# A change to a kernel

A Trainium2 kernel in raw Bass. Each change is traced through the code before it is run; then its result is given, and at the end why.

## The inputs

From the reference program:

~~~python
D_MODEL = 1024
BATCH = 1
SEQ = 512
DEPTH = 2
HEAD_DIM = 64
N_A_LAYERS = DEPTH // 2
N_B_LAYERS = DEPTH - N_A_LAYERS
FOX_HEADS = D_MODEL // HEAD_DIM
SWA_Q_HEADS = D_MODEL // HEAD_DIM
SWA_KV_HEADS = SWA_Q_HEADS // 8
SWA_GROUP = SWA_Q_HEADS // SWA_KV_HEADS
WINDOW = 128
Q_BLOCK = 128
D_FF = 4 * D_MODEL
N_BUCKETS = 32
REL_MAX_DIST = 128
NORM_EPS = 1e-6
kernel_name = "yoco_fox_swa_sink_hybrid"
_drawn_inputs = setup_inputs
def setup_inputs(seed: int = 0) -> dict:
    key = jax.random.key(seed)
    ks = jax.random.split(key, 20)
    f32 = jnp.float32
    hw = FOX_HEADS * HEAD_DIM
    qw = SWA_Q_HEADS * HEAD_DIM
    kvw = SWA_KV_HEADS * HEAD_DIM
    def nrm(k, shape, fan_in):
        return jax.random.normal(k, shape, f32) * (fan_in ** -0.5)
    def gain(k, shape):
        return 1.0 + 0.05 * jax.random.normal(k, shape, f32)
    return {
        "x": jax.random.normal(ks[0], (BATCH, SEQ, D_MODEL), f32),
        "g_attn": gain(ks[1], (DEPTH, D_MODEL)),
        "g_mlp": gain(ks[2], (DEPTH, D_MODEL)),
        "w_in_a": nrm(ks[3], (N_A_LAYERS, D_MODEL, 3 * hw + FOX_HEADS), D_MODEL),
        "b_f": 3.0 + 0.5 * jax.random.normal(ks[4], (N_A_LAYERS, FOX_HEADS), f32),
        "gq_a": gain(ks[5], (N_A_LAYERS, HEAD_DIM)),
        "gk_a": gain(ks[6], (N_A_LAYERS, HEAD_DIM)),
        "w_out_a": nrm(ks[7], (N_A_LAYERS, hw, D_MODEL), hw),
        "g_kv": gain(ks[8], (D_MODEL,)),
        "w_kv": nrm(ks[9], (D_MODEL, 2 * kvw), D_MODEL),
        "gk_b": gain(ks[10], (HEAD_DIM,)),
        "w_q_b": nrm(ks[11], (N_B_LAYERS, D_MODEL, qw), D_MODEL),
        "gq_b": gain(ks[12], (N_B_LAYERS, HEAD_DIM)),
        "sinks": 0.5 * jax.random.normal(ks[13], (N_B_LAYERS, SWA_Q_HEADS), f32),
        "rel_bias": 0.2 * jax.random.normal(ks[14], (N_BUCKETS, SWA_Q_HEADS), f32),
        "w_out_b": nrm(ks[15], (N_B_LAYERS, qw, D_MODEL), qw),
        "w_up": nrm(ks[16], (DEPTH, D_MODEL, D_FF), D_MODEL),
        "w_down": nrm(ks[17], (DEPTH, D_FF, D_MODEL), D_FF),
    }
def setup_inputs(seed=0):
    import zlib
    import numpy as np
    out = dict(_drawn_inputs(seed))
    spreads = {}
    factors = {'gq_a': 3.57,
     'gk_a': 3.5,
     'g_kv': 5.081,
     'gk_b': 8.0,
     'gq_b': 8.0,
     'sinks': 64.0,
     'rel_bias': 3.375}
    for name, (base, spread) in spreads.items():
        noise = np.random.default_rng([zlib.crc32(name.encode()), seed]).standard_normal(out[name].shape)
        drawn = base * np.exp(spread * noise) if base else spread * noise
        out[name] = __import__('jax').numpy.asarray(drawn.astype(out[name].dtype))
    for name, factor in factors.items():
        out[name] = (out[name] * factor).astype(out[name].dtype)
    return out
~~~

## The kernel

This version passes the check below. Parts that the changes do not touch are left out, as marked.

~~~python
from contextlib import ExitStack
import numpy as np
import concourse.bass as bass
from concourse import mybir
ALU = mybir.AluOpType
ACT = mybir.ActivationFunctionType
F32 = mybir.dt.float32
F32R = mybir.dt.float32r
AX_X = mybir.AxisListType.X
P = 128
D = 1024
T = 512
HD = 64
HEADS = 16
PAIRS = HEADS // 2
F = 4 * D
KC = D // P
TB = T // P
FH = F // 2 // P
WINDOW = 128
# ... lines 21 to 31 left out
U_Q = 49
N_UNITS = 89
FILL_V, FILL_ATTN0, FILL_OUT_A, FILL_MLP0, FILL_KV, FILL_Q, FILL_OUT_B, FILL_MLP1 = range(8)
# ... lines 35 to 60 left out
def build(nc, x, g_attn, g_mlp, w_in_a, b_f, gq_a, gk_a, w_out_a, g_kv, w_kv, gk_b,
          w_q_b, gq_b, sinks, rel_bias, w_out_b, w_up, w_down, consts, out):
    with ExitStack() as ctx:
# ... lines 64 to 75 left out
        def sem(name):
            return ctx.enter_context(nc.semaphore(name))
# ... lines 78 to 88 left out
        qkn = sb("qkn", [P, 2, T])
# ... lines 90 to 99 left out
        sinkb = sb("sinkb", [P, HEADS])
        nsink = sb("nsink", [P, HEADS])
        nm = sb("nm", [P, 2, TB])
        rel = sb("rel", [P, HEADS])
        v_rst = sb("v_rst", [P, TB])
        area = cursor[0]
        KB = 1024
        o_t = at("o_t", [P, KC, T], F32, area + 78 * KB)
        hank = at("hank", [P, HEADS, 2 * WINDOW], F32, area + 78 * KB)
# ... lines 109 to 118 left out
        ext_sb = at("ext_sb", [HEADS, 384], F32, area + 46 * KB)
        v_all = at("v_all", [P, PAIRS, TB, P], F32, area)
# ... lines 121 to 125 left out
        pick = at("pick", [64, HEADS], F32, area + 76 * KB)
# ... lines 127 to 134 left out
        hk_hi = at("hk_hi", [P, HEADS, 2 * WINDOW], F32R, area)
        hk_lo = at("hk_lo", [P, HEADS, 2 * WINDOW], F32R, area + 16 * KB)
# ... lines 137 to 141 left out
        q_raw = at("q_raw", [P, 2, T], F32, area + 34 * KB)
# ... lines 143 to 145 left out
        kd_hi = at("kd_hi", [P, 2, T], F32R, area + 65 * KB)
# ... lines 147 to 153 left out
        ext = nc.dram_tensor("ext", [HEADS, 384], F32, kind="Internal").ap()
# ... lines 155 to 203 left out
        fox_v_ready = sem("fox_v_ready")
        ones_ready = sem("ones_ready")
        fox_max_scores_done = sem("fox_max_scores_done")
        fox_max_ready = sem("fox_max_ready")
        fox_diag_ready = sem("fox_diag_ready")
        fox_scores_done = sem("fox_scores_done")
        fox_probs_ready = sem("fox_probs_ready")
        fox_out_done = sem("fox_out_done")
        fox_recip_step = sem("fox_recip_step")
        fox_recip_refined = sem("fox_recip_refined")
        fox_out_stored = sem("fox_out_stored")
        hankel_hi_ready = sem("hankel_hi_ready")
        hankel_lo_ready = sem("hankel_lo_ready")
        kv_chunk_used = sem("kv_chunk_used")
        swa_raw_ready = sem("swa_raw_ready")
        v_turned = sem("v_turned")
        v_t_ready = sem("v_t_ready")
        swa_squared = sem("swa_squared")
        swa_squares_split = sem("swa_squares_split")
        swa_summed = sem("swa_summed")
        swa_ln_step = sem("swa_ln_step")
# ... lines 225 to 230 stand in the diff
        swa_max_scores_done = sem("swa_max_scores_done")
        swa_max_found = sem("swa_max_found")
        swa_max_ready = sem("swa_max_ready")
        swa_diag_ready = sem("swa_diag_ready")
        swa_scores_done = sem("swa_scores_done")
        swa_sinks_done = sem("swa_sinks_done")
        swa_sinks_ready = sem("swa_sinks_ready")
        swa_probs_ready = sem("swa_probs_ready")
        swa_out_done = sem("swa_out_done")
        swa_den_ready = sem("swa_den_ready")
        swa_recip_step = sem("swa_recip_step")
        swa_recip_refined = sem("swa_recip_refined")
        swa_v_ready = sem("swa_v_ready")
        swa_out_stored = sem("swa_out_stored")
        u_ready = sem("u_ready")
        r_made = sem("r_made")
        r_hi_ready = sem("r_hi_ready")
        r_lo_ready = sem("r_lo_ready")
        fin_ready = sem("fin_ready")
        fin_turned = sem("fin_turned")
        out_copied = sem("out_copied")
        out_stored = [sem("out_stored0"), sem("out_stored1")]
        def after(eng, s, count):
            if not (isinstance(count, int) and count <= 0):
# ... lines 255 to 260 left out
        def _(sp):
# ... lines 262 to 269 left out
            for v in range(4):
# ... lines 271 to 276 left out
                if v == 1:
# ... lines 278 to 285 left out
                    sp.dma_start(bf[0:HEADS, :], b_f[0].rearrange("(h o) -> h o", o=1)).then_inc(wf_landed, 16)
                    sp.dma_start(wf[:, :, 0:HEADS], w_in[:, :, 3 * D:3 * D + HEADS]).then_inc(wf_landed, 16)
# ... lines 288 to 292 left out
            with sp.Fori(0, PAIRS // 2) as i:
# ... lines 294 to 301 left out
            def load_mlp(d):
                layer, half = d // 2, d % 2
                up = w_up[layer].rearrange("(k p) n -> p k n", p=P)
                with sp.Fori(0, 4) as i:
                    for j in range(2):
                        u = U_UP[d] + j
                        load(u + 2 * i, u % 2, up[:, :, bass.ds(i * 512 + 256 * j + half * (F // 2), 256)], k=KC)
                down = w_down[layer, half * (F // 2):(half + 1) * (F // 2), :].rearrange("(k p) n -> p k n", p=P)
# ... lines 310 to 317 left out
            hank_src = bass.AP(ext.tensor, 0, [[1, P], [384, HEADS], [1, 2 * WINDOW]])
            sp.dma_start(hank[:], hank_src).then_inc(hank_landed, 16)
# ... lines 320 to 322 left out
            for v in range(4):
                load(U_Q + v, (U_Q + v) % 2, wq[:, :, 256 * v:256 * v + 256], k=KC)
# ... lines 325 to 334 left out
        def _(pool):
            nc.gpsimd.memset(wf[:], 0.0).then_inc(wf_zero, 1)
            def low(u, s):
                pool.wait_ge(w_hi_ready, u + 1)
                for q in range(4):
                    c = slice(q * UNIT // 4, (q + 1) * UNIT // 4)
                    ins = nc.gpsimd.tensor_tensor(w_lo[:, s, c], stage[:, s, c], w_hi[:, s, c].bitcast(F32),
                                                  ALU.subtract)
                ins.then_inc(w_lo_ready, 1)
            def low_squares(lo, hi, t, ready, count, split):
                pool.wait_ge(ready, count)
                nc.gpsimd.tensor_tensor(lo[:], sqt[:, t, :], hi[:].bitcast(F32), ALU.subtract).then_inc(split, 1)
            def fox_squares(i, t):
                low_squares(fox_sq_lo, fox_sq_hi, t, fox_squared, 2 * i + t + 1, fox_squares_split)
            with pool.Fori(0, U_PAIR // 2 + 1) as i:
                low(2 * i, 0)
                low(2 * i + 1, 1)
            def fox_step(i, s):
                fox_squares(i, 0)
                low(U_PAIR + i + 1, s)
                fox_squares(i, 1)
            fox_step(1, 0)
            with pool.Fori(1, PAIRS // 2) as t:
                fox_step(2 * t, 1)
                fox_step(2 * t + 1, 0)
            low(U_PAIR + PAIRS + 1, 1)
            with pool.Fori((U_PAIR + PAIRS + 2) // 2, (U_Q + 1) // 2) as i:
# ... lines 362 to 379 stand in the diff
            with pool.Fori((u + 1) // 2, N_UNITS // 2) as i:
                low(2 * i, 0)
                low(2 * i + 1, 1)
            low(N_UNITS - 1, 0)
        @block.scalar
        def _(act):
            def split(count, u, s):
                act.wait_ge(landed[s], 16 * count)
                after(act, w_used, u - 1)
                nc.scalar.activation(w_hi[:, s, :], stage[:, s, :], ACT.Copy).then_inc(w_hi_ready, 1)
            act.preload_act_table_set("natural_log_exp_and_others")
            act.dma_start(g_in[:], g_attn.rearrange("l (k p) -> (l k) p", p=P)).then_inc(gain_landed, 16)
            def norm_square(q, h_base, c, slot):
                act.wait_ge(h_written, h_base + c + 1)
                after(act, norm_accumulated, 9 * q + c if not (q == 0 and isinstance(c, int) and c < 2) else 0)
                src = hT[:, bass.ds(c, 1), :].rearrange("p a n -> p (a n)")
                nc.scalar.activation(sqt[:, slot, :], src, ACT.Square).then_inc(norm_squared, 1)
            def norm_rstd(q):
                act.wait_ge(norm_summed, q + 1)
                nc.scalar.activation(rst[:, 0, :], ps[:, 7, :], ACT.Ln, bias=EPS).then_inc(norm_ln_step, 1)
# ... lines 400 to 420 left out
            for c in range(KC):
                h_hi(FILL_V, 0, c)
                if 2 <= c < 6:
                    if c == 2:
                        act.wait_ge(landed[1], 16)
                    quarter = slice((c - 2) * UNIT // 4, (c - 1) * UNIT // 4)
                    ins = nc.scalar.activation(w_hi[:, 1, quarter], stage[:, 1, quarter], ACT.Copy)
# ... lines 428 to 449 left out
            def fox_square(i, t):
# ... lines 451 to 455 left out
                nc.scalar.activation(raw[:, t, :], ps[:, t, :], ACT.Copy)
                ins = nc.scalar.activation(sqt[:, t, :], ps[:, t, :], ACT.Square)
                if not (isinstance(i, int) and i == 0):
# ... lines 459 to 468 left out
            def fox_hi(i):
                act.wait_ge(fox_normed, 2 * i + 2)
                for e in range(2):
                    after(act, fox_scores_done, 2 * i - 1 + e)
                    own = slice(64 * e, 64 * e + 64)
                    nc.scalar.activation(qk_hi[own, :, e, :], qkn[own], ACT.Copy).then_inc(fox_hi_ready, 1)
            def fox_cross(i):
                for e in range(2):
                    own, other = slice(64 * e, 64 * e + 64), slice(64 - 64 * e, 128 - 64 * e)
                    nc.scalar.activation(qk_x[own, 0, e, :], qkn[own, 0, :], ACT.Copy)
                    nc.scalar.activation(qk_x[other, 1, e, :], qkn[own, 1, :], ACT.Copy).then_inc(fox_cross_ready, 1)
# ... lines 480 to 494 left out
            def fox_den(j):
                for e in range(2):
                    act.wait_ge(fox_out_done, 2 * j + e + 1)
                    own, other = slice(64 * e, 64 * e + 64), slice(64 - 64 * e, 128 - 64 * e)
                    after(act, fox_out_stored, 2 * j)
                    ins = nc.scalar.activation(ct[own, 3, :], ps[other, 4 + 3 * e, :], ACT.Copy)
# ... lines 501 to 503 left out
            def fox_step(i, landed_count, s):
                fox_square(i, 0)
                split(landed_count, U_PAIR + i + 1, s)
                if isinstance(i, int) and i == 1:
                    fox_cross(0)
                fox_rstd(i, 0)
                if isinstance(i, int) and i == 7:
                    for c in range(5):
                        out_hi(0, fox_out_stored, c)
# ... lines 513 to 519 left out
            def out_hi(which, ready, c):
                act.wait_ge(ready, 2 * c + 2)
                nc.scalar.activation(o_hi[which][:, c, :], o_t[:, c, :], ACT.Copy).then_inc(xn_hi_ready, 1)
# ... lines 523 to 536 left out
            out_hi(0, fox_out_stored, 5)
            fox_exp(7, 1)
            out_hi(0, fox_out_stored, 6)
            fox_den(7)
            act.wait_ge(fox_v_ready, PAIRS)
            out_hi(0, fox_out_stored, KC - 1)
# ... lines 543 to 553 left out
            def mlp_up(d):
                def unit(i, s, count):
                    split(count, U_UP[d] + i + 2, (U_UP[d] + s) % 2)
                    act.wait_ge(u_ready, 8 * d + i + 1)
                    nc.scalar.activation(r_hi[:, bass.ds(2 * i, 2), :], qkn[:], ACT.Square, scale=0.5
# ... lines 559 to 590 left out
            def swa_rstd(m):
                act.wait_ge(swa_summed, m + 1)
                after(act, swa_normed, m)
# ... lines 594 to 598 left out
            def swa_hi(i):
                act.wait_ge(swa_normed, i + 2)
                after(act, swa_scores_done, TB * i)
                for e in range(2):
                    own = slice(64 * e, 64 * e + 64)
                    ins = nc.scalar.activation(q_hl[own, e, :], qkn[own, 0, :], ACT.Copy)
                ins.then_inc(swa_hi_ready, 1)
            def swa_exp(j, kb):
                act.wait_ge(swa_scores_done, TB * j + kb + 1)
                after(act, swa_out_done, 2 * j)
                n = 2 * P if kb < TB - 1 else P
                nc.scalar.activation(swa_p[:, :, 2 * P * kb:2 * P * kb + n],
                                     ps[:, 2 + kb, 0:2 * n].rearrange("p (e n) -> p e n", e=2), ACT.Exp
                                     ).then_inc(swa_probs_ready, 1)
            def swa_sink(j, e):
                act.wait_ge(swa_sinks_done, 2 * j + e + 1)
                after(act, swa_den_ready, 2 * j)
                nc.scalar.activation(psink[e][:], ps[:, 2 + e, :], ACT.Exp, bias=sinkb[:, 2 * j + e:2 * j + e + 1]
                                     ).then_inc(swa_sinks_ready, 1)
            def swa_probs(j):
                for kb in range(TB):
                    swa_exp(j, kb)
                for e in range(2):
                    swa_sink(j, e)
            def swa_rec(j):
                act.wait_ge(swa_den_ready, 2 * j + 2)
                after(act, swa_out_stored, 2 * j)
                reciprocal(q_rec[:], qkn[:, 1, :], swa_recip_step, j)
# ... lines 627 to 662 stand in the diff
            out_hi(1, swa_out_stored, 7)
            out_units(1, 3, FILL_MLP1, 32)
            mlp_up(2)
            split_units(U_DOWN[2] + 2, 8)
            mlp_up(3)
            for n in range(KC):
                if n + 2 < KC:
                    u = U_DOWN[3] + n + 2
                    split(u // 2 + SLOT, u, u % 2)
                if n >= 1:
                    turn_out = n - 1
                    act.wait_ge(fin_turned, turn_out + 1)
                    after(act, out_stored[turn_out % 2], 16 * (turn_out // 2))
                    nc.scalar.activation(out_sb[:, turn_out % 2], ps[:, 6 + turn_out % 2, :].rearrange(
                        "p (b n) -> p b n", b=TB), ACT.Copy).then_inc(out_copied, 1)
            act.wait_ge(fin_turned, KC)
            act.wait_ge(out_stored[1], 16 * (KC // 2 - 1))
            nc.scalar.activation(out_sb[:, 1], ps[:, 7, :].rearrange("p (b n) -> p b n", b=TB),
                                 ACT.Copy).then_inc(out_copied, 1)
        @block.vector
        def _(dve):
# ... lines 684 to 712 left out
            def out_lo(which, fill, c):
                dve.wait_ge(xn_hi_ready, KC * fill + c + 1)
                V.tensor_tensor(o_lo[which][:, c, :], o_t[:, c, :], o_hi[which][:, c, :].bitcast(F32),
                                ALU.subtract).then_inc(xn_ready, 1)
# ... lines 717 to 725 left out
            V.tensor_tensor(ext_sb[:], ps[0:HEADS, 6, 0:384], ctemp[0:HEADS, C_NEG - C_TEMP:C_NEG - C_TEMP + 384],
# ... lines 727 to 741 left out
            for dst, src in ((ident_r, ident), (blk_r, blk), (anti_r, C_ANTI), (ones_r, C_ONES), (maskA_r, C_MASKA), (maskT_r, C_MASKT)):
                if isinstance(src, int):
                    src = ctemp[:, src - C_TEMP:src - C_TEMP + P]
                V.tensor_copy(dst[:], src)
            V.tensor_tensor(pick[:], ident[0:64, 0:HEADS], ident[0:64, 32:32 + HEADS], ALU.add)
# ... lines 747 to 750 left out
            def v_out(v):
                dve.wait_ge(w_used, U_V + v + 1)
                bank = V_BANKS[v]
                for half in range(2):
                    src = ps[:, bank:bank + 2, :].rearrange("p a (b n) -> p (a b) n", b=2)[:, :, half * P:(half + 1) * P]
                    ins = V.tensor_tensor(v_all[:, 2 * v + half], src, v_rst[:, :, None].to_broadcast([P, TB, P]), ALU.mult)
# ... lines 757 to 766 left out
            for e in range(2):
                rows = slice(64 - 64 * e, 128 - 64 * e)
# ... lines 769 to 796 left out
            def fox_norm(i, t):
# ... lines 798 to 800 left out
                V.scalar_tensor_tensor(out=qkn[:, t, :], in0=raw[:, t, :], scalar=half_gains[:, t:t + 1],
                                       in1=rst[:, t, :], op0=ALU.mult, op1=ALU.mult).then_inc(fox_normed, 1)
            def fox_lo(i):
                for e in range(2):
                    dve.wait_ge(fox_hi_ready, 2 * i + e + 1)
                    own, other = slice(64 * e, 64 * e + 64), slice(64 - 64 * e, 128 - 64 * e)
                    V.tensor_tensor(qk_x[other, 0, e, :], qkn[own, 0, :], qk_hi[own, 0, e, :].bitcast(F32), ALU.subtract)
                    V.tensor_tensor(qk_x[own, 1, e, :], qkn[own, 1, :], qk_hi[own, 1, e, :].bitcast(F32),
# ... lines 809 to 828 left out
            def fox_out(j):
                dve.wait_ge(fox_recip_step, 2 * j + 2)
                reciprocal(ct[:, 2, :], ct[:, 3, :], fox_recip_refined, j)
                for e in range(2):
                    own = slice(64 * e, 64 * e + 64)
                    dst = o_t[own, bass.ds(j, 1), :].rearrange("p a n -> p (a n)")
                    V.tensor_tensor(dst, ps[own, 4 + 3 * e, :], ct[own, 2, :], ALU.mult).then_inc(fox_out_stored, 1)
            def fox_step(i):
                fox_max(i - 1)
                fox_norm(i, 0)
                if isinstance(i, int) and i == 7:
                    for c in range(5):
                        out_lo(0, FILL_OUT_A, c)
# ... lines 842 to 858 left out
            for c in range(5, KC - 1):
                out_lo(0, FILL_OUT_A, c)
            fox_out(7)
            out_lo(0, FILL_OUT_A, KC - 1)
# ... lines 863 to 876 left out
            def mlp_up(d):
                scale = rst[:, 0:1, :].to_broadcast([P, 2, T])
                with dve.Fori(0, 4) as t:
                    for j in range(2):
                        i = 2 * t + j
                        dve.wait_ge(w_used, U_UP[d] + i + 1)
                        V.scalar_tensor_tensor(out=qkn[:], in0=ps[:, 2 * j:2 * j + 2, :], scalar=0.0, in1=scale,
                                               op0=ALU.max, op1=ALU.mult).then_inc(u_ready, 1)
                        dve.wait_ge(u_ready, 8 * d + i + 1)
                        V.scalar_tensor_tensor(out=sqt[:], in0=qkn[:], scalar=0.25, in1=qkn[:], op0=ALU.mult,
# ... lines 887 to 892 left out
            def mlp_down(d, q=None, fill=None):
                if q is not None:
                    acc_zero()
                with dve.Fori(0, 4) as t:
                    for j in range(2):
                        dve.wait_ge(w_used, U_DOWN[d] + 2 * t + j + 1)
                        add_chunk(4 + j, 2 * t + j)
                        if q is not None:
# ... lines 901 to 903 left out
            mlp_up(0)
            mlp_down(0)
            mlp_up(1)
            mlp_down(1, 2, FILL_KV)
            for c in range(2):
                h_lo(FILL_Q, c)
            norm_refine(2)
            for c in range(2, 5):
                h_lo(FILL_Q, c)
            def swa_raw(m, bank, dst):
                V.tensor_tensor(dst, ps[:, bank, :], rst[:, 0, :], ALU.mult).then_inc(swa_raw_ready, 1)
            def swa_query_raw(i):
                if i % 2 == 0:
                    dve.wait_ge(swa_q_projected, i // 2 + 1)
                else:
                    dve.wait_ge(w_used, U_Q + i // 2 + 1)
                swa_raw(i + 1, Q_BANKS[i], q_raw[:, i % 2, :])
            def swa_norm(m, raw, dst, gain):
                dve.wait_ge(swa_rstd_ready, m + 1)
                newton(sqt[:, 0, :], ps[:, 1, :], q_rst[:], swa_rstd_refined, 2 * m + 2)
# ... lines 924 to 930 stand in the diff
                    ins = V.tensor_tensor(q_hl[other, e, :], qkn[own, 0, :], q_hl[own, e, :].bitcast(F32), ALU.subtract)
                ins.then_inc(swa_lo_ready, 1)
            dve.wait_ge(w_used, U_KV + 1)
            swa_raw(0, 1, qkn[:, 1, :])
            for c in range(5, KC):
# ... lines 936 to 958 stand in the diff
                    after(dve, swa_diag_ready, 2 * j - 1 + e)
                    b = 2 + 2 * e
                    V.tensor_reduce(nm[:, e, 1:3], ps[:, b, :].rearrange("p (b n) -> p b n", b=2), AX_X, ALU.max,
                                    negate=True)
                    V.tensor_reduce(nm[:, e, 3:4], ps[:, b + 1, 0:256], AX_X, ALU.max, negate=True)
                    V.tensor_reduce(nm[:, e, 0:1], ps[:, b + 1, 256:384], AX_X, ALU.max, negate=True).then_inc(swa_max_found, 1)
                    dve.wait_ge(swa_max_found, 2 * j + e + 1)
                    V.tensor_scalar(nm[:, e, :], nm[:, e, :], nsink[:, bass.ds(2 * j + e, 1)], None,
                                    ALU.min).then_inc(swa_max_ready, 1)
                    dve.wait_ge(swa_max_ready, 2 * j + e + 1)
                    after(dve, swa_sinks_done, 2 * j - 1 + e)
                    V.tensor_tensor(swa_diag[:, e, :].rearrange("p (b n) -> p b n", b=TB),
# ... lines 971 to 976 stand in the diff
                    own, other = slice(64 * e, 64 * e + 64), slice(64 - 64 * e, 128 - 64 * e)
                    V.tensor_tensor(qkn[own, 1, :], ps[other, 6 + e, :], psink[e][other, :], ALU.add).then_inc(swa_den_ready, 1)
            def swa_out(j):
                dve.wait_ge(swa_recip_step, 2 * j + 2)
                reciprocal(q_rec[:], qkn[:, 1, :], swa_recip_refined, j)
                for e in range(2):
                    own = slice(64 * e, 64 * e + 64)
                    V.tensor_tensor(o_t[own, j, :], ps[own, 6 + e, :], q_rec[own, :], ALU.mult).then_inc(swa_out_stored, 1)
            for j in range(PAIRS - 1):
                swa_max(j)
                if j:
                    swa_out(j - 1)
# ... lines 989 to 1002 stand in the diff
            out_lo(1, FILL_OUT_B, KC - 1)
            add_out(1, 3, FILL_MLP1)
            mlp_up(2)
            mlp_down(2)
            mlp_up(3)
            for n in range(KC):
                dve.wait_ge(w_used, U_DOWN[3] + n + 1)
                after(dve, fin_turned, n - 1)
                V.tensor_tensor(qkn[:, n % 2, :], hT[:, n, :], ps[:, 4 + n % 2, :], ALU.add).then_inc(fin_ready, 1)
        @block.tensor
        def _(pe):
            mm = nc.tensor.matmul
            def three(out_, st_hi, st_lo, mv_hi, mv_lo, start, stop):
                mm(out_, st_hi, mv_hi, start=start, stop=False)
                mm(out_, st_hi, mv_lo, start=False, stop=False)
                return mm(out_, st_lo, mv_hi, start=False, stop=stop)
            pe.wait_ge(consts_landed, 16)
            pe.wait_ge(gain_landed, 16)
            nc.tensor.transpose(ps[:, 7, 0:16], g_in[:], ident[0:16, 0:16]).then_inc(gains_turned, 1)
            for b in range(TB):
# ... lines 1023 to 1033 left out
            for v in range(4):
# ... lines 1035 to 1041 left out
                for k in range(KC):
                    if v == 0:
                        pe.wait_ge(xn_ready, k + 1)
                    if (v, k) == (1, 5):
                        pe.wait_ge(ctemp_landed, 16)
                        pe.wait_ge(small_landed, 16 * 8)
                        mm(ps[0:HEADS, 6, 0:384], rel[0:N_BUCKETS, :],
# ... lines 1049 to 1057 left out
                        nc.tensor.transpose(ps[:, 6, 0:28], g_in2[:], ident[0:28, 0:28]).then_inc(gains_turned, 1)
                    for b in range(TB):
                        o = ps[:, V_BANKS[v] + b // 2, 256 * (b % 2):256 * (b % 2) + 256]
                        xs = slice(b * P, (b + 1) * P)
                        ins = three(o, xn_hi[:, k, xs], xn_lo[:, k, xs], wh[:, k, :], wl[:, k, :],
                                    k == 0 and b % 2 == 0, k == KC - 1 and b % 2 == 1)
                    if v == 3 and k < KC - 1:
                        ins.then_inc(v_chunk_used, 1)
                ins.then_inc(w_used, 1)
            pe.wait_ge(wf_split, 2)
            pe.wait_ge(constants_ready, 3)
            for k in range(KC):
                pe.wait_ge(xn_ready, KC * FILL_ATTN0 + k + 1)
                ins = three(ps[:, 6, :], wf_hi[:, k, :], wf_lo[:, k, :], xn_hi[:, k, :], xn_lo[:, k, :],
                            k == 0, k == KC - 1)
            ins.then_inc(gate_projected, 1)
            pe.wait_ge(v_stored, 4)
            def proj_pair(i, s, t, sum_before=None):
                if t == 0:
                    pe.wait_ge(w_lo_ready, U_PAIR + i + 1)
                after(pe, fox_rstd_refined, 4 * i - 3 + 2 * t)
# ... lines 1079 to 1085 stand in the diff
            def fox_sum(i, t):
                if isinstance(i, int) and i == 0:
                    pe.wait_ge(fox_squared, t + 1)
                    mm(ps[:, t, :], blk, sqt[:, t, :], start=True, stop=True).then_inc(fox_summed, 1)
                else:
                    pe.wait_ge(fox_squares_split, 2 * i + t - 1)
                    mm(ps[:, t, :], blk_r[:], fox_sq_hi[:], start=True, stop=False)
                    mm(ps[:, t, :], blk_r[:], fox_sq_lo[:], start=False, stop=True).then_inc(fox_summed, 1)
            def fox_max_scores(j):
                def tile(e, qb, bank, c0, start=True):
                    n = (qb + 1) * P
                    mm(ps[:, bank, c0:c0 + n], qk_hi[:, 0, e, qb * P:(qb + 1) * P], qk_hi[:, 1, e, 0:n],
                       start=start, stop=False)
                for e in range(2):
                    b0, b1, b2 = SCORE_BANKS[e]
                    pe.wait_ge(fox_hi_ready, 2 * j + e + 1)
                    pe.wait_ge(fox_c_ready, 2 * j + e + 1)
                    tile(e, 3, b0, 0)
                    mm(ps[:, b0, 3 * P:], ident_r[:], maskA_r[:], start=False, stop=True)
                    tile(e, 2, b1, 0)
                    tile(e, 0, b1, 3 * P, False)
# ... lines 1107 to 1113 left out
            def fox_scores(j):
                pe.wait_ge(fox_lo_ready, 2 * j + 2)
                pe.wait_ge(fox_cross_ready, 2 * j + 2)
                for e in range(2):
                    pe.wait_ge(fox_diag_ready, 2 * j + e + 1)
                    b0, b1, b2 = SCORE_BANKS[e]
                    for kb, bank, c0, start in ((0, b0, 0, True), (3, b1, 0, True), (1, b1, P, False), (2, b2, 0, True)):
                        n = (TB - kb) * P
                        o = ps[:, bank, c0:c0 + n]
                        ks, qs = slice(kb * P, (kb + 1) * P), slice(kb * P, T)
# ... lines 1124 to 1126 left out
                        if kb in (0, 2):
                            ins = mm(ps[:, bank, 0:P], ident_r[:], maskT_r[:], start=False, stop=True)
                        if kb == 1:
# ... lines 1130 to 1132 left out
            def fox_pv(j):
                pe.wait_ge(fox_v_ready, j + 1)
                for e in range(2):
                    pe.wait_ge(fox_probs_ready, 2 * j + e + 1)
                    for kb, src in ((0, 0), (1, 640), (2, 1024), (3, 512)):
                        n = (TB - kb) * P
                        ins = mm(ps[:, 4 + 3 * e, kb * P:T], vx[:, kb, HD * e:HD * e + P], pT[:, e, src:src + n],
                                 start=(kb == 0), stop=(kb == TB - 1))
# ... lines 1141 to 1144 left out
            def fox_step(i, s):
                proj_pair(i, s, 0, (0, 1) if isinstance(i, int) and i == 1 else None)
# ... lines 1147 to 1166 left out
            def out_piece(which, j, halves, steps):
                u = U_OUT[which] + j
                fill = [FILL_OUT_A, FILL_OUT_B][which]
                wh = w_hi[:, u % 2, :].rearrange("p (k n) -> p k n", k=KC)
                wl = w_lo[:, u % 2, :].rearrange("p (k n) -> p k n", k=KC)
                for k in steps:
                    pe.wait_ge(w_lo_ready, u + 1)
                    pe.wait_ge(xn_ready, KC * fill + k + 1)
                    for n in halves:
                        ins = three(ps[:, 2 * j + n, :], wh[:, k, n * P:(n + 1) * P], wl[:, k, n * P:(n + 1) * P],
                                    o_hi[which][:, k, :], o_lo[which][:, k, :], k == 0, k == KC - 1)
                if steps[-1] == KC - 1:
                    ins.then_inc(w_used, 1)
# ... lines 1180 to 1185 left out
            def mlp_up(d, fill, k_waits, q=None):
                u = U_UP[d]
                if q is not None:
                    pe.wait_ge(h_written, 14 if d == 0 else 38)
                unit_d(u, u % 2, 0, fill, k_waits)
                if q is not None:
# ... lines 1192 to 1198 left out
            def down_unit(u, s, bank, d=None):
# ... lines 1200 to 1202 left out
                for k in range(FH):
                    if d is not None and k % 2 == 0:
# ... lines 1205 to 1218 left out
            both = range(2)
            pe.wait_ge(fox_rstd_refined, 4 * PAIRS - 1)
            out_piece(0, 0, both, range(0, 3))
            fox_max_scores(PAIRS - 1)
            out_piece(0, 0, both, range(3, 5))
            fox_scores(PAIRS - 1)
            fox_pv(PAIRS - 1)
            out_piece(0, 0, both, range(5, 7))
            out_piece(0, 1, both, range(0, 3))
            out_piece(0, 0, both, range(7, 8))
            out_piece(0, 1, both, range(3, 8))
# ... lines 1230 to 1246 left out
            def swa_proj(i, k_waits=False, sum_before=None, ks=range(KC)):
                v, n = i // 2, i % 2
                u = U_Q + v
# ... lines 1250 to 1255 left out
                wh = w_hi[:, s, :].rearrange("p (k n) -> p k n", k=KC)
                wl = w_lo[:, s, :].rearrange("p (k n) -> p k n", k=KC)
                for k in ks:
                    if k_waits:
                        pe.wait_ge(xn_ready, KC * FILL_Q + k + 1)
                    if sum_before is not None and k == sum_before[1]:
                        swa_sum(sum_before[0])
                    ins = three(ps[:, bank, :], wh[:, k, n * P:(n + 1) * P], wl[:, k, n * P:(n + 1) * P],
                                xn_hi[:, k, :], xn_lo[:, k, :], k == 0, k == KC - 1)
                if ks[-1] == KC - 1:
                    ins.then_inc(w_used if n else swa_q_projected, 1)
            def swa_sum(m):
                pe.wait_ge(swa_squared, m + 1)
                if m == 0:
                    pe.wait_ge(swa_raw_ready, 1)
                after(pe, swa_rstd_refined, 2 * m - 1)
                if m < 3:
                    mm(ps[:, 1, :], blk, sqt[:, 0, :], start=True, stop=True).then_inc(swa_summed, 1)
                else:
                    pe.wait_ge(swa_squares_split, m - 2)
                    mm(ps[:, 1, :], blk_r[:], swa_sq_hi[:], start=True, stop=False)
# ... lines 1277 to 1283 stand in the diff
                    same, before = hk_hi[:, 2 * j + e, 0:P], hk_hi[:, 2 * j + e, P:2 * P]
                    twice = anti_r[:, None, :].to_broadcast([P, 2, P])
                    for qb, bank, c0, start in ((1, b, 0, True), (2, b, 256, False), (3, b + 1, 0, True),
                                                (0, b + 1, 256, False)):
                        n = 2 * P if qb else P
                        k0 = max(qb - 1, 0) * P
                        mm(ps[:, bank, c0:c0 + n], q_hl[:, e, qb * P:(qb + 1) * P], kd_hi[:, g, k0:k0 + n],
                           start=start, stop=False)
                    of_b = ps[:, b, :].rearrange("p (t s n) -> p t s n", t=2, s=2)
                    mm(of_b[:, :, 0, :], before, twice, start=False, stop=False)
                    mm(of_b[:, :, 1, :], same, twice, start=False, stop=True)
                    mm(ps[:, b + 1, 0:P], before, anti_r[:], start=False, stop=False)
                    mm(ps[:, b + 1, P:3 * P].rearrange("p (a n) -> p a n", a=2), same, twice,
                       start=False, stop=True).then_inc(swa_max_scores_done, 1)
# ... lines 1298 to 1303 stand in the diff
                    o = ps[:, 2 + kb, 0:2 * n].rearrange("p (e n) -> p e n", e=2)
                    mm(o, kd_hi[:, g, ks], q_hl[:, :, qs], start=True, stop=False)
                    mm(o, kd_lo[:, g, ks], q_hl[:, :, qs], start=False, stop=False)
                    mm(o, ones_r[:], swa_diag[:, :, qs], start=False, stop=False)
                    mm(o, anti_r[:], hk_lo[:, 2 * j:2 * j + 2, 0:n], start=False, stop=False)
                    mm(o, anti_r[:], hk_hi[:, 2 * j:2 * j + 2, 0:n], start=False, stop=True).then_inc(swa_scores_done, 1)
                for e in range(2):
                    pe.wait_ge(swa_probs_ready, TB * j + e + 1)
                    mm(ps[:, 2 + e, :], ones_r[:], swa_diag[:, e, :], start=True, stop=True).then_inc(swa_sinks_done, 1)
            def swa_pv(j):
                g = j // (PAIRS // 2)
                after(pe, swa_out_stored, 2 * j)
                for qb in range(TB):
                    pe.wait_ge(swa_probs_ready, TB * j + qb + 1)
                    for e in range(2):
                        for kb in range(max(qb - 1, 0), qb + 1):
                            src = 256 * kb + P * (qb - kb)
                            ins = mm(ps[:, 6 + e, qb * P:(qb + 1) * P], swa_vx[:, g, kb, HD * e:HD * e + P],
                                     swa_p[:, e, src:src + P], start=(kb == max(qb - 1, 0)), stop=(kb == qb))
                        if qb == TB - 1:
                            ins.then_inc(swa_out_done, 1)
            swa_proj(0, True, (0, 2))
            pe.wait_ge(v_t_ready, 1)
            for b in range(TB):
                ins = nc.tensor.transpose(ps[:, 7, b * P:(b + 1) * P], v_t[:, b * P:(b + 1) * P], ident)
            ins.then_inc(v_turned, 1)
            swa_proj(1, False, (1, 2))
            swa_proj(2, ks=range(4))
            pe.wait_ge(swa_raw_ready, 3)
            for j in range(PAIRS - 1):
                swa_max_scores(j)
                if j == 0:
                    swa_proj(2, False, (2, 6), range(4, KC))
                elif j + 2 < PAIRS:
# ... lines 1338 to 1359 stand in the diff
            proj_out_rest(1)
            mlp_up(2, FILL_MLP1, True, 3)
            mlp_down(2)
            mlp_up(3, FILL_MLP1, False)
            pe.wait_ge(h_written, H_BASE[3])
            def turn_out(n):
                pe.wait_ge(fin_ready, n + 1)
                after(pe, out_copied, n - 1)
                for b in range(TB):
                    ins = nc.tensor.transpose(ps[:, 6 + n % 2, b * P:(b + 1) * P], qkn[:, n % 2, b * P:(b + 1) * P], ident)
                ins.then_inc(fin_turned, 1)
            for n in range(KC):
                after(pe, fin_ready, n - 1)
                down_unit(U_DOWN[3] + n, (U_DOWN[3] + n) % 2, 4 + n % 2, 3 if n == 0 else None)
                if n >= 1:
                    turn_out(n - 1)
            turn_out(KC - 1)
_INS = ["x", "g_attn", "g_mlp", "w_in_a", "b_f", "gq_a", "gk_a", "w_out_a", "g_kv", "w_kv", "gk_b",
        "w_q_b", "gq_b", "sinks", "rel_bias", "w_out_b", "w_up", "w_down"]
def kernel(**inputs):
    import numpy as _np
# ... lines 1381 to 1393 left out
~~~

## The check

Each version is built for the chip and then run in the instruction-level simulator with its race detector on. The run must end, and the outputs must be finite and agree with the reference within bounds. A version can fail by a data race, a semaphore race, a deadlock, NaN or inf, wrong values, a read of memory that it has not written, or a refusal by the build. The simulator fills memory that was never written with NaN and refuses most reads of bytes that still belong to an earlier tile.

## Change 1, to the kernel above

~~~diff
--- before.py
+++ after.py
@@ -225,6 +225,8 @@
         swa_rstd_ready = sem("swa_rstd_ready")
         swa_rstd_refined = sem("swa_rstd_refined")
         swa_normed = sem("swa_normed")
+        key_hi_ready = sem("key_hi_ready")
+        key_lo_ready = sem("key_lo_ready")
         swa_hi_ready = sem("swa_hi_ready")
         swa_lo_ready = sem("swa_lo_ready")
         swa_q_projected = sem("swa_q_projected")
@@ -362,18 +364,20 @@
                 low(2 * i, 0)
                 low(2 * i + 1, 1)
             low(U_Q + 1, (U_Q + 1) % 2)
-            pool.wait_ge(hankel_hi_ready, 1)
-            for half in range(2):
-                heads = slice(half * HEADS // 2, (half + 1) * HEADS // 2)
+            def hankel_low(j):
+                pool.wait_ge(hankel_hi_ready, j + 1)
+                heads = slice(2 * j, 2 * j + 2)
                 nc.gpsimd.tensor_tensor(hk_lo[:, heads, :], hank[:, heads, :], hk_hi[:, heads, :].bitcast(F32),
                                         ALU.subtract).then_inc(hankel_lo_ready, 1)
-                if half == 0:
-                    low(U_Q + 2, (U_Q + 2) % 2)
+            hankel_low(0)
+            low(U_Q + 2, (U_Q + 2) % 2)
             for j in range(PAIRS - 2):
+                hankel_low(j + 1)
                 low_squares(swa_sq_lo, swa_sq_hi, 0, swa_squared, j + 4, swa_squares_split)
                 if j % 2 == 1:
                     u = U_Q + 3 + j // 2
                     low(u, u % 2)
+            hankel_low(PAIRS - 1)
             u = U_Q + PAIRS // 2 + 2
             low(u, u % 2)
             assert (u + 1) % 2 == 0
@@ -627,36 +631,43 @@
             def split_q(v):
                 u = U_Q + v
                 split(u // 2 + SLOT, u, u % 2)
+            def hankel_hi(j):
+                heads = slice(2 * j, 2 * j + 2)
+                nc.scalar.activation(hk_hi[:, heads, :], hank[:, heads, :], ACT.Copy).then_inc(hankel_hi_ready, 1)
+            def key_hi(g):
+                for half in range(2):
+                    ins = nc.scalar.activation(kd_hi[64 * half:64 * half + 64, g, :], qkn[64 * g:64 * g + 64, 1, :],
+                                               ACT.Copy)
+                ins.then_inc(key_hi_ready, 1)
             swa_square(0, qkn[:, 1, :])
             split_q(1)
             swa_rstd(0)
             act.wait_ge(hank_landed, 16)
-            nc.scalar.activation(hk_hi[:], hank[:], ACT.Copy).then_inc(hankel_hi_ready, 1)
+            hankel_hi(0)
+            act.wait_ge(swa_normed, 1)
+            key_hi(0)
             swa_square(1, q_raw[:, 0, :])
-            act.wait_ge(swa_normed, 1)
-            for g in range(2):
-                for half in range(2):
-                    ins = nc.scalar.activation(kd_hi[64 * half:64 * half + 64, g, :], qkn[64 * g:64 * g + 64, 1, :],
-                                               ACT.Copy)
-            ins.then_inc(swa_hi_ready, 1)
             swa_rstd(1)
+            key_hi(1)
             swa_hi(0)
             swa_square(2, q_raw[:, 1, :])
             split_q(2)
             for j in range(PAIRS - 1):
+                hankel_hi(j + 1)
                 swa_rstd(j + 2)
-                if j == 5:
-                    for c in range(4):
-                        out_hi(1, swa_out_stored, c)
-                swa_probs(j)
+                if j >= 2:
+                    out_hi(1, swa_out_stored, j - 2)
+                for kb in range(TB):
+                    swa_exp(j, kb)
                 swa_hi(j + 1)
+                for e in range(2):
+                    swa_sink(j, e)
                 if j + 2 < PAIRS:
                     swa_square(j + 3, q_raw[:, j % 2, :])
                 swa_rec(j)
                 if j % 2 == 1:
                     split_q(3 + j // 2)
-            for c in range(4, 6):
-                out_hi(1, swa_out_stored, c)
+            out_hi(1, swa_out_stored, 5)
             swa_probs(7)
             out_hi(1, swa_out_stored, 6)
             swa_rec(7)
@@ -924,7 +935,7 @@
                 V.scalar_tensor_tensor(out=dst, in0=raw, scalar=half_gains[:, gain:gain + 1], in1=q_rst[:],
                                        op0=ALU.mult, op1=ALU.mult).then_inc(swa_normed, 1)
             def swa_lo(i):
-                dve.wait_ge(swa_hi_ready, i + 2)
+                dve.wait_ge(swa_hi_ready, i + 1)
                 after(dve, swa_scores_done, TB * i)
                 for e in range(2):
                     own, other = slice(64 * e, 64 * e + 64), slice(64 - 64 * e, 128 - 64 * e)
@@ -936,23 +947,24 @@
                 h_lo(FILL_Q, c)
             V.tensor_tensor(v_t[:], ps[:, 2, :], rst[:, 0, :], ALU.mult).then_inc(v_t_ready, 1)
             V.memset(swa_vx[:, :, :, HD:2 * HD], 1.0)
-            swa_norm(0, qkn[:, 1, :], qkn[:, 1, :], 3)
-            swa_query_raw(0)
-            swa_norm(1, q_raw[:, 0, :], qkn[:, 0, :], 2)
-            swa_query_raw(1)
-            dve.wait_ge(swa_hi_ready, 1)
-            for g in range(2):
+            def key_lo(g):
+                dve.wait_ge(key_hi_ready, g + 1)
                 for half in range(2):
                     ins = V.tensor_tensor(kd_lo[64 * half:64 * half + 64, g, :], qkn[64 * g:64 * g + 64, 1, :],
                                           kd_hi[64 * g:64 * g + 64, g, :].bitcast(F32), ALU.subtract)
-            ins.then_inc(swa_lo_ready, 1)
-            swa_lo(0)
+                ins.then_inc(key_lo_ready, 1)
+            swa_norm(0, qkn[:, 1, :], qkn[:, 1, :], 3)
+            swa_query_raw(0)
+            key_lo(0)
             dve.wait_ge(v_turned, 1)
             for g in range(2):
                 src = ps[:, 7, :].rearrange("p (b n) -> p b n", b=TB)[:, :, HD * g:HD * g + HD]
                 for half in range(2):
                     ins = V.tensor_scalar(swa_vx[:, g, :, 2 * HD * half:2 * HD * half + HD], src, -0.5, None, ALU.mult)
             ins.then_inc(swa_v_ready, 1)
+            swa_norm(1, q_raw[:, 0, :], qkn[:, 0, :], 2)
+            swa_query_raw(1)
+            swa_lo(0)
             def swa_max(j):
                 for e in range(2):
                     dve.wait_ge(swa_max_scores_done, 2 * j + e + 1)
@@ -971,6 +983,8 @@
                                     ident[:, None, :].to_broadcast([P, TB, P]),
                                     nm[:, e, :, None].to_broadcast([P, TB, P]), ALU.mult).then_inc(swa_diag_ready, 1)
             def swa_den(j):
+                if j == 0:
+                    dve.wait_ge(key_lo_ready, 2)
                 for e in range(2):
                     dve.wait_ge(swa_out_done, 2 * j + e + 1)
                     dve.wait_ge(swa_sinks_ready, 2 * j + e + 1)
@@ -989,14 +1003,15 @@
                 swa_norm(j + 2, q_raw[:, (j + 1) % 2, :], qkn[:, 0, :], 2)
                 if j + 2 < PAIRS:
                     swa_query_raw(j + 2)
-                if j == 5:
-                    for c in range(4):
-                        out_lo(1, FILL_OUT_B, c)
+                if j == 0:
+                    key_lo(1)
                 swa_lo(j + 1)
                 swa_den(j)
+                if j >= 2:
+                    out_lo(1, FILL_OUT_B, j - 2)
             swa_max(7)
             swa_out(6)
-            for c in range(4, 7):
+            for c in range(5, 7):
                 out_lo(1, FILL_OUT_B, c)
             swa_den(7)
             swa_out(7)
@@ -1079,7 +1094,7 @@
                 wh = w_hi[:, s, :].rearrange("p (t k n) -> p t k n", t=2, k=KC)
                 wl = w_lo[:, s, :].rearrange("p (t k n) -> p t k n", t=2, k=KC)
                 for k in range(KC):
-                    if k == 2 and sum_before is not None:
+                    if sum_before is not None and k == (2 if isinstance(sum_before[0], int) and sum_before[0] == 0 else 4):
                         fox_sum(*sum_before)
                     ins = three(ps[:, t, :], wh[:, t, k], wl[:, t, k], xn_hi[:, k, :], xn_lo[:, k, :], k == 0, k == KC - 1)
                 ins.then_inc(w_used if t else fox_q_projected, 1)
@@ -1277,7 +1292,8 @@
                     mm(ps[:, 1, :], blk_r[:], swa_sq_lo[:], start=False, stop=True).then_inc(swa_summed, 1)
             def swa_max_scores(j):
                 g = j // (PAIRS // 2)
-                pe.wait_ge(swa_lo_ready, j + 2)
+                pe.wait_ge(swa_lo_ready, j + 1)
+                pe.wait_ge(hankel_hi_ready, j + 1)
                 after(pe, swa_sinks_ready, 2 * j)
                 for e in range(2):
                     b = 2 + 2 * e
@@ -1298,6 +1314,7 @@
             def swa_scores(j):
                 g = j // (PAIRS // 2)
                 pe.wait_ge(swa_diag_ready, 2 * j + 2)
+                pe.wait_ge(hankel_lo_ready, j + 1)
                 for kb in range(TB):
                     n = 2 * P if kb < TB - 1 else P
                     ks, qs = slice(kb * P, (kb + 1) * P), slice(kb * P, kb * P + n)
@@ -1338,22 +1355,24 @@
                     swa_proj(j + 2, False, (j + 2, 2))
                 if j == 6:
                     pe.wait_ge(swa_raw_ready, PAIRS + 1)
-                    out_piece(1, 0, range(1), range(0, 4))
+                    out_piece(1, 0, range(1), range(0, 2))
                     swa_sum(PAIRS)
+                    out_piece(1, 0, range(1), range(2, 5))
                 if j == 0:
                     pe.wait_ge(swa_v_ready, 1)
-                    pe.wait_ge(hankel_lo_ready, 1)
+                    pe.wait_ge(key_lo_ready, 1)
                 if j == PAIRS // 2:
-                    pe.wait_ge(hankel_lo_ready, 2)
+                    pe.wait_ge(key_lo_ready, 2)
                 swa_scores(j)
                 swa_pv(j)
             swa_max_scores(PAIRS - 1)
             pe.wait_ge(swa_rstd_refined, 2 * PAIRS + 1)
-            out_piece(1, 0, range(1, 2), range(0, 4))
+            out_piece(1, 0, range(1, 2), range(0, 5))
+            out_piece(1, 0, both, range(5, 6))
             swa_scores(PAIRS - 1)
             swa_pv(PAIRS - 1)
             pe.wait_ge(swa_sinks_ready, 2 * PAIRS)
-            out_piece(1, 0, both, range(4, 7))
+            out_piece(1, 0, both, range(6, 7))
             out_piece(1, 1, both, range(0, 3))
             out_piece(1, 0, both, range(7, 8))
             out_piece(1, 1, both, range(3, 8))
~~~

### Trace

1. Hunks in order.
- Semaphores: `key_hi_ready` and `key_lo_ready` are new.
- Pool: `hk_lo` is made per head pair by `hankel_low(j)`, with `hankel_lo_ready` counting to 8.
- ACT: `hankel_hi(j)` per pair, `key_hi(g)` per group. `swa_hi(j + 1)` moves ahead of the sinks. `out_hi(1, ..)` is spread over j = 2..6, then 5, 6, 7.
- DVE `swa_lo`: waits `i + 1` on `swa_hi_ready`.
- DVE prologue: `key_lo(g)` replaces the joint loop, and the `swa_vx` fill comes before `swa_norm(1)`.
- DVE `swa_den(0)`: waits `key_lo_ready` 2.
- DVE loop: `key_lo(1)` at j = 0; `out_lo` moves to after `swa_den(j)`, for j >= 2; the tail becomes `range(5, 7)`.
- PE `proj_pair`: the sum goes before k = 4 unless the pair is the literal 0.
- PE `swa_max_scores` and `swa_scores`: new hankel waits, and `swa_lo_ready` at `j + 1`.
- PE loop and tail: `out_piece(1, 0, ..)` is cut as 0..1, 2..4, 5, 6, 7 over banks 0 and 1; the key waits change.

2. Renumbered counts. `swa_hi_ready` is now raised only by `swa_hi(i)`, so `swa_lo(i)` waiting `i + 1` meets its own increment (i = 0: 1; i = 7: 8). `swa_lo_ready` is raised only by `swa_lo`, and `swa_max_scores(j)` waits `j + 1`. These agree.

3. Keys. `key_hi(0)` reads `qkn[0:64, 1, :]` after `act.wait_ge(swa_normed, 1)`; `key_lo(0)` waits `key_hi_ready` 1 and reads `kd_hi` on the same rows and group. Can PE read `kd_hi[:, 0]` too early? `swa_lo(0)` follows `key_lo(0)` on DVE, and PE waits `swa_lo_ready` 1, so the wait on `key_hi_ready` precedes it. For group 1, `key_lo(1)` stands before `swa_lo(1)`, and `swa_max_scores(4)` needs `swa_lo_ready` 5. `kd_lo` is covered by `key_lo_ready` 1 before scores(0) and 2 before scores(4). Does `swa_den(0)`, writing `qkn[own, 1, :]`, overwrite unread keys? Its wait for `key_lo_ready` 2 includes `key_hi(1)` through the wait on `key_hi_ready` 2. Closed.

4. Hankel against `o_t`. Both start at `area + 78 * KB`. Pair j of `hank` is 2 x 256 x 4 = 2048 bytes, and `o_t[:, j, :]` is 512 x 4 = 2048 bytes, so they coincide. Does `swa_out(j)` overwrite a pair still to be split? It follows `swa_den(j)`, which waits `swa_out_done` from `swa_pv(j)`. That follows `swa_scores(j)`, where PE waited `hankel_lo_ready` j + 1, which in turn needed `hankel_hi_ready` j + 1. Pair 3 is therefore read by ACT and Pool before `swa_out(3)`. Closed. ACT issues `hankel_hi(j + 1)` first in trip j (pair 7 in trip 6), and Pool reaches `hankel_low(7)` after its loop of six trips plus `hankel_low(0)`: 0, 1..6, 7. The counts reach 8.

5. ACT order in trip j. `swa_hi(j + 1)` before the sinks needs `swa_normed` j + 3, from `swa_norm(j + 2)` in DVE trip j. DVE reaches that after `swa_max(j)` and `swa_out(j - 1)`, neither of which needs the sinks of j. The overwrite of `q_hl` is guarded by `swa_scores_done` TB*(j + 1), already met by `swa_exp(j, 3)`. No cycle here.

6. Prologue. DVE waits `v_turned` before `swa_norm(1)`. PE makes `v_turned` after `swa_proj(0, True, (0, 2))` and `v_t_ready`; that projection includes `swa_sum(0)`, which needs `swa_squared` 1 and `swa_raw_ready` 1, both independent of `swa_norm(1)`. `swa_sum(1)` needs `swa_rstd_refined` 1, which comes from `swa_norm(0)`. No cycle in the printed lines. Lines 1250 to 1255 are left out and are not relied on.

7. `proj_pair`. The sum goes to another step of k; the matmuls before it do not depend on that sum in the printed lines. Lines 1147 to 1166 are left out, so the other callers cannot be followed.

8. `out_lo` against `out_piece`, the moved producer and its consumer. `FILL_OUT_B` is 6, so PE waits `xn_ready, KC * fill + k + 1` = 49 + k. `out_lo(1, FILL_OUT_B, c)` raises `xn_ready` by one, for c in order. DVE has `if j >= 2: out_lo(1, FILL_OUT_B, j - 2)` after `swa_den(j)`:
- trip 2 gives c = 0 and xn_ready 49;
- trip 3 gives c = 1 and 50;
- trip 4 gives c = 2 and 51;
- trip 5 gives c = 3 and 52;
- trip 6 gives c = 4 and 53, only after `swa_den(6)`.
The ACT side is earlier: `out_hi` for c = 4 stands in trip 6 before `swa_exp(6, ..)` and waits `swa_out_stored` 10, set by `swa_out(4)` in DVE trip 5. That side can advance.

9. PE in trip 6. After `swa_max_scores(6)` and `swa_raw_ready` 9 it runs `out_piece(1, 0, range(1), range(0, 2))` (49, 50: available from trips 2 and 3), `swa_sum(PAIRS)`, then `out_piece(1, 0, range(1), range(2, 5))`. Its steps need 51, 52 and, at k = 4, 53. Only then come `swa_scores(6)` and `swa_pv(6)`. Can 53 arrive first? DVE in trip 6 passes `swa_max(6)`, `swa_out(5)`, `swa_norm(8)` (served by `swa_sum(8)`, already issued), then `swa_lo(7)`.
`swa_lo(7)` itself waits `swa_scores_done` TB*7 = 28, set by scores(6), and `swa_hi_ready` 8, whose `swa_hi(7)` stands behind `swa_exp(6, ..)` on ACT. Both need `swa_scores(6)`, which PE has not reached. `swa_den(6)` beyond it also waits `swa_out_done` 13 from `swa_pv(6)`.

10. Could another increment supply 53? The loop's `out_lo` calls before `swa_lo(7)` are c = 0..3 only. Fills are counted eight apiece, and the old text used `range(0, 4)` at this point with c = 0..3 made in trip 5. ACT waits in `swa_exp(6, 0)` for `swa_scores_done` 25, so it cannot advance either. PE holds at 53 with the semaphore at 52; DVE waits on PE and ACT; ACT waits on PE. Each queue is fixed in order, so this does not depend on timing.

11. Remaining places. The PE tail steps 0..4 for bank 1, then 5, 6 and 7, would each occur once per bank. Bank 1 is written after `swa_rstd_refined` 17, so it follows the last use by `swa_norm(8)`. They come after the stall.

12. Forecast. The keys, the per-pair Hankel split and its overlay with `o_t` are ordered by the printed waits. The certain fault is the cycle in trip 6: k = 4 of `range(2, 5)` needs `out_lo` of chunk 4, which stands behind work needing `swa_scores(6)`. No earlier race appears in the printed lines, so a hang is expected on every schedule.

Verdict before the run: it deadlocks (chance of passing: 3 in 100).

### Result

The version deadlocked.

~~~text
DeadlockException: Deadlock detected!
simulate(): machine quiescent with 15 timeline(s) still parked — deadlock:
  Core 0: ACT waits for PE, PE waits for DVE, DVE waits for ACT.
  The program has branches, so an instruction said to be still to come may never run.
  Core 0: ACT is stuck at I-1815 (EventSemaphore, just before kernel.py:614): swa_scores_done (Sem186) is 24 and must be >= 25. PE I-6697 (Matmult, kernel.py:1326) would add 1, but comes 8 instructions after I-6688, where PE is stuck; 7 more instructions would add to it.
  Core 0: PE is stuck at I-6688 (Matmult, kernel.py:1031): xn_ready (Sem129) is 52 and must be >= 53. DVE I-3466 (TensorTensor, kernel.py:726) would add 1, but comes 7 instructions 
~~~

## Trying a fix

Steps 8 to 10 found this: PE holds `xn_ready` 52 against 53, ACT `swa_scores_done` 24 against 25; DVE's own wait is cut off. Chunk 4 must precede `swa_lo(7)`. Moving `out_lo` there, rather than shortening PE's `range(2, 5)`, keeps the change's early work.

~~~diff
--- before.py
+++ after.py
@@ -1006,8 +1006,8 @@
                 if j == 0:
                     key_lo(1)
+                if j >= 2:
+                    out_lo(1, FILL_OUT_B, j - 2)
                 swa_lo(j + 1)
                 swa_den(j)
-                if j >= 2:
-                    out_lo(1, FILL_OUT_B, j - 2)
             swa_max(7)
             swa_out(6)
~~~

In trip 6 `out_lo` of chunk 4 now needs only `out_hi`, which follows `swa_rstd(8)` and `swa_out(4)`; `swa_sum(8)` precedes PE's wait for 53. The tail still supplies 54 to 56 in order. Earlier `o_lo` writes in trips 2 to 5 could meet a left-out overlay, and the stall may have hidden a tail fault. Both seem unlikely, since `out_hi` already waits for the matching `swa_out`. Chance of passing: 90 in 100.

The patched version passed the check.

The run confirms that the cycle is gone; the patched version was not run on a chip. The patch cures the fault and keeps the change's schedule except that `swa_lo(j + 1)` and `swa_den(j)` now stand behind the `out_hi` wait from trip 2 on.

"Chunk 4 must precede `swa_lo(7)`" holds only while PE keeps `range(2, 5)` ahead of `swa_scores(6)`; taking k = 4 of bank 0 after `swa_pv(6)` and before k = 5 would also break the cycle by the printed waits, but that was not run.

## Why change 1 failed

On queues fixed in order, a consumer may ask before a given instruction only for work that its producer reaches without that instruction. The rule comes from the code. Before the change PE took four chunks there, all made a trip earlier.

The waits cannot be met in any timing, so a chip would hang too: the Trainium skill's page on debugging hangs lists unsatisfiable semaphore waits as a cause.

The trace in hindsight. The forecast was right, and steps 8 to 10 decided it. The message names DVE as waiting for ACT, which fits the first wait in `swa_lo(7)`, `swa_hi_ready` 8, which step 9 names second.

Step 7 left open the callers in lines that are left out. Step 11's "so it follows the last use by `swa_norm(8)`" rested on the unprinted `newton` body. The patched version keeps the key, Hankel and `proj_pair` edits, so the check found no fault in them; it settles nothing about the chip.

To carry over. When a consumer's loop is extended or its producer is moved, find the trip in which each chunk is made, and check that nothing ahead of it on the producer's queue waits, directly or through another engine, for work the consumer issues after asking for that chunk.
